# Gated compressed, selected, windowed and differential attention layer with projections and residual

A Trainium2 kernel in raw Bass, and a series of changes to it. Each change is traced through the code, then its result is given.

The kernel streams 92 weight chunks through four `raw` slots; ScalarE and VectorE split each projection chunk into the float32r parts `whi` and `wlo`, and TensorE forms three products per pair of parts into PSUM. The input projections, blocks 0 to 14, rotate through the `acc` banks (use 3 alone takes a bank of `S`) and feed rotary embedding, the attention units, the compressed branch and the gates, which use the banks of `S` and `O`. Chunks 76 to 91 multiply the mixed heads `mixT` by the output weights, and `residual` adds each output tile into `x_nat` before the final norm. Each engine has its own instruction stream, and counted semaphores order them: `acc_done` announces a finished bank, `acc_read` its release by VectorE or ScalarE, `chunk_used` and `hi_ready`/`lo_ready` the weight slots, and `mix_hi`/`mix_lo` the mixed heads.

## The inputs

The reference program's inputs, by name, type and shape:

~~~text
x: float32 [1, 256, 2048]
norm_w: float32 [1, 2048]
w_in: float32 [1, 2048, 7704]
cmp_pos: float32 [1, 32, 128]
cmp_k_w1: float32 [1, 4096, 512]
cmp_k_w2: float32 [1, 512, 128]
cmp_v_w1: float32 [1, 4096, 512]
cmp_v_w2: float32 [1, 512, 128]
lam_q1: float32 [1, 128]
lam_k1: float32 [1, 128]
lam_q2: float32 [1, 128]
lam_k2: float32 [1, 128]
subln_w: float32 [1, 256]
w_out: float32 [1, 2048, 2048]
final_norm_w: float32 [2048]
~~~

## The kernel

This version passes the check below. Parts that the changes do not touch are left out, as marked.

~~~python
from contextlib import ExitStack
import numpy as np
import concourse.bass as bass
from concourse import mybir
P = 128
D_MODEL, SEQ, HEAD = 2048, 256, 128
TT = SEQ // P
KT = D_MODEL // P
CH = 4
NB = 512
CMP_BLOCK, CMP_STRIDE, CMP_HIDDEN = 32, 16, 512
N_CMP = (SEQ - CMP_BLOCK) // CMP_STRIDE + 1
NC = 16
SCALE = float(HEAD) ** -0.5
NEG = -1e30
NORM_EPS, SUBLN_EPS = 1e-6, 1e-5
LAMBDA_INIT = 0.8 - 0.6
THETA = 10000.0
COLS = {}
_at = 0
for _n, _w in (("qa", 1024), ("kc", 256), ("vc", 256), ("ks", 256), ("vs", 256), ("kw", 256), ("vw", 256),
               ("gate", 24), ("za", 1024), ("qb", 1024), ("kb", 1024), ("vb", 1024), ("zb", 1024)):
    COLS[_n] = (_at, _w)
    _at += _w
N_GATE = 24
BLOCKS = [("kc", "vc"), ("ks", "kw"), ("vs", "vw"), ("qa", 0), ("qa", 1), ("qb", 0), ("kb", 0), ("qb", 1),
          ("kb", 1), ("vb", 0), ("vb", 1), ("za", 0), ("za", 1), ("zb", 0), ("zb", 1)]
N_IN = len(BLOCKS)
N_OUT = D_MODEL // NB
_in = [("in", b, j) for b in range(N_IN) for j in range(KT // CH)]
_cmp = [(w, 0, j) for w in ("ck", "cv") for j in range(CMP_BLOCK // CH)]
STREAM = _in[:9]
for _i in range(16):
    STREAM += ([_in[9 + _i]] if _i < 2 else [_in[8 + _i]] if _i > 2 else []) + [_cmp[_i]]
STREAM += _in[24:]
STREAM += [("out", n, j) for n in range(N_OUT) for j in range(KT // CH)]
N_CHUNKS = len(STREAM)
LAST = {s[:2]: c for c, s in enumerate(STREAM)}
HALVED = [c for c, s in enumerate(STREAM) if s[0] not in ("ck", "cv")]
PLACE = {c: i for i, c in enumerate(HALVED)}
ROPE = [0, 1, 3, 4, 5, 6, 7, 8]
HEADS_AT = {0: 7, 1: 9, 3: 24, 4: 32, 5: 42, 6: 46, 7: 50, 8: 54}
GATE_AT = 11
CMP_SCORES_AT = 42
UNIT_AT = [40, 44, 48, 52, 56, 60]
N_UNITS = len(UNIT_AT)
N_A = 4
K_END, V_END = LAST["ck", 0], LAST["cv", 0]
W_PIECES = [(0, i, 1) for i in range(4)] + [(c, i, 2) for c in (1, 2, 3) for i in (0, 2)]
X_PIECES = [(0, 1), (1, 3), (4, 4), (8, 4), (12, 4)]
WARM_UP = 44
RELOAD = 72
RAW, SPLIT = 4, 3
C_COS, C_SIN, C_ID, C_CADD, C_C01, C_SEL, C_HM, C_HALF = 0, 128, 256, 384, 416, 448, 480, 488
C_N = 492
def unit_a(u):
    return u // 2, 1 + u % 2
def program(nc, stream, w_gate, xT, x, norm_w, cmp_pos, ck_w2, cv_w2, lam, subln_w, final_w, consts, out):
    f32, f32r, bf16 = mybir.dt.float32, mybir.dt.float32r, mybir.dt.bfloat16
    ALU, ACT, AX = mybir.AluOpType, mybir.ActivationFunctionType, mybir.AxisListType
    with ExitStack() as ctx:
        base = (nc.sbuf_base + 31) // 32 * 32
        top = [base]
        def region(n):
            top[0] += n
            return top[0] - n
        def sb(name, shape, dt=f32, at=None):
            n = int(np.prod(shape[1:])) * (2 if dt == bf16 else 4)
            return nc.alloc_sbuf_tensor_at(name, shape, dt, offset=region((n + 31) // 32 * 32) if at is None else at)
        r_x = region(4 * TT * D_MODEL)
        x_nat = sb("x_nat", [P, TT, D_MODEL], at=r_x)
        pT_lo = sb("pT_lo", [P, 3, NB], f32r, at=r_x)
        va_lo = sb("va_lo", [P, TT, NB], f32r, at=r_x + 4 * 3 * NB)
        hT = [sb("hT_hi", [P, KT, SEQ], f32r), sb("hT_lo", [P, KT, SEQ], f32r)]
        raw = sb("raw", [P, RAW, CH * NB])
        whi = sb("whi", [P, SPLIT, CH * NB], f32r)
        wlo = sb("wlo", [P, SPLIT, CH * NB], f32r)
        r1, r2, r3 = region(32768), region(16384), region(8192)
        r_e, r_p = region(6144), region(6144)
        r_s = region(8192)
        stage = sb("stage", [P, TT, NB], at=r_s)
# ... lines 82 to 118 left out
        gwf = sb("gwf", [P, KT, N_GATE], at=r_e)
        gw = sb("gw", [P, KT * 64 + 64], f32r, at=r_e + 4 * KT * N_GATE)
        pT = sb("pT_hi", [P, 3, NB], f32r, at=r_p)
        junk = sb("junk", [P, 2, NB], at=r_p)
        kvcT = sb("kvcT", [P, 4, SEQ], at=r_p)
        assert top[0] <= nc.sbuf_usable_end, (top[0], nc.sbuf_usable_end)
        cos = const[:, C_COS:C_COS + 128].rearrange("p (t d) -> p t d", t=TT)
        sin = const[:, C_SIN:C_SIN + 128].rearrange("p (t d) -> p t d", t=TT)
        ident = const[:, C_ID:C_ID + 128]
        cadd = const[:, C_CADD:C_CADD + 32].rearrange("p (t n) -> p t n", t=TT)
        c01 = const[:, C_C01:C_C01 + 32].rearrange("p (t n) -> p t n", t=TT)
        sel4, sel2 = const[:, C_SEL:C_SEL + 32], const[0:64, C_SEL:C_SEL + N_GATE]
        headmask = const[:, C_HM:C_HM + 8]
        half = const[:, C_HALF:C_HALF + 4]
        ident16, mask16 = const16[:, 0:P], const16[:, P:2 * P]
        rstd, nrstd, ssq = small[:, 0:2], small[:, 2:4], small[:, 4:6]
        nmax, sums, coef = small[:, 6:14], small[:, 14:22], small[:, 22:30]
        nlam, lamd = small[:, 30:31], small[:, 32:34]
        ssb, rsb = small[:, 34:38], small[:, 38:42]
        ssy, rsy = small[:, 42:50], small[:, 50:52]
        ssyt = small[:, 52:54]
        posT = sb("posT", [P, CMP_BLOCK])
        cstat = sb("cstat", [P, 2, TT * 8])
        assert top[0] <= nc.sbuf_usable_end, (top[0], nc.sbuf_usable_end)
        def bank(name, n=1):
            return ctx.enter_context(nc.psum_tensor(name, [P, n, NB] if n > 1 else [P, NB], f32))
        acc = [bank(f"acc{i}") for i in range(3)]
        S = bank("S", 3)
        O = bank("O", 2)
        def acc_bank(n):
            return S[:, 0, :] if n == 3 else acc[n if n < 3 else (n - 4) % 3][:, :]
        def last_use(n):
            return None if n < 4 else n - 4 if n < 7 else n - 3
        def sem(name):
            return ctx.enter_context(nc.semaphore(name))
        raw_in = [sem(f"raw_in{i}") for i in range(RAW)]
        hi_ready, lo_ready = sem("hi_ready"), sem("lo_ready")
        chunk_used = sem("chunk_used")
        xT_in = [sem(f"xT_in{i}") for i in range(len(X_PIECES))]
        w_in = [sem(f"w_in{i}") for i in range(len(W_PIECES))]
        nw_in, x_in, const_in, subw_in, fw_in, w2_in, gw_in, lam_in = (
            sem(n) for n in ("nw_in", "x_in", "const_in", "subw_in", "fw_in", "w2_in", "gw_in", "lam_in"))
        h_hi, h_lo = sem("h_hi"), sem("h_lo")
        first_hi, first_lo = sem("first_hi"), sem("first_lo")
        x_squared, rstd_steps, tables = sem("x_squared"), sem("rstd_steps"), sem("tables")
        acc_done = sem("acc_done")
        acc_read = {"v": sem("acc_read_v"), "s": sem("acc_read_s")}
        rope_ready = sem("rope_ready")
        heads_turned, heads_taken = sem("heads_turned"), sem("heads_taken")
        mask_ready = sem("mask_ready")
        blk_zero, blk_sum = sem("blk_zero"), sem("blk_sum")
        hid_done, hid_taken, hid_turned, hid_act = (sem(n) for n in ("hid_done", "hid_taken", "hid_turned", "hid_act"))
        cmp_out, kcmp_ready, vbd_ready = sem("cmp_out"), sem("kcmp_ready"), sem("vbd_ready")
        gw_hi, gw_lo, g_done, g_taken, g_turned, g_exp = (
            sem(n) for n in ("gw_hi", "gw_lo", "g_done", "g_taken", "g_turned", "g_exp"))
        lam_sums, lam_exp = sem("lam_sums"), sem("lam_exp")
        scores_done, max_ready, exp_done, probs_ready = (
            sem(n) for n in ("scores_done", "max_ready", "exp_done", "probs_ready"))
        probs_turned, pT_hi_ready, pT_lo_ready, pv_done, o_taken = (
# ... lines 178 to 186 left out
        READERS = {b: "v" for b in range(N_IN + N_OUT)}
        READERS.update({0: "vs", 2: "sv", 9: "sv", 10: "sv", 11: "s", 12: "s", 13: "s", 14: "s"})
        def reads(engine, uses):
            return sum(engine in READERS[n // TT] for n in range(uses))
        def values(b, t):
            at = slice(0, NB) if b == 2 else slice((b - 9) * NB, (b - 8) * NB)
            return [m[:, t, at] for m in ((va, va_lo) if b == 2 else (vb, vb_lo))]
        def block_of(c):
            kind, b, _ = STREAM[c]
            return b if kind == "in" else N_IN + b
        def ends(c):
            return c in LAST.values()
        def wait_used(eng, c):
            if c in (K_END, V_END):
                eng.wait_ge(hid_done, 1 + (STREAM[c][0] == "cv"))
            elif ends(c):
                eng.wait_ge(acc_done, TT * (block_of(c) + 1))
            else:
                eng.wait_ge(chunk_used, sum(not ends(i) for i in range(c + 1)))
        def firsts(c, k):
            return sum(c2 < c or (c2 == c and k2 <= k) for c2, k2, n in W_PIECES if k2 + n < CH)
        block = ctx.enter_context(nc.Block())
        @block.sync
        def _(sp):
# ... lines 211 to 217 left out
            for c in range(RAW, N_CHUNKS):
                before = c - RAW
                if before in PLACE:
                    sp.wait_ge(hi_ready, PLACE[before] + 1)
                    sp.wait_ge(lo_ready, PLACE[before] + 1)
                else:
                    wait_used(sp, before)
                if c == RELOAD:
                    sp.wait_ge(pv_done, TT * N_UNITS)
                    sp.dma_start(x_nat[:, :, :], x.rearrange("(t p) d -> p t d", p=P)).then_inc(x_in, 16)
                sp.dma_start(raw[:, c % RAW, :], stream[c, :, :]).then_inc(raw_in[c % RAW], 16)
                if RAW < c <= RAW + TT:
                    t = c - RAW - 1
                    sp.dma_start(x_nat[:, t, :], x[t * P:(t + 1) * P, :]).then_inc(x_in, 16)
            for t in range(TT):
                for n in (1, 0, 2, 3):
                    if n:
                        sp.wait_ge(y_out_v, (N_OUT - 1) * t + n)
                    else:
                        sp.wait_ge(y_out_s, t + 1)
                    sp.dma_start(out[t * P:(t + 1) * P, n * NB:(n + 1) * NB], x_nat[:, t, n * NB:(n + 1) * NB])\
                        .then_inc(stored, 16)
            sp.wait_ge(stored, 16 * TT * N_OUT)
        @block.gpsimd
        def _(pool):
            def link(ins):
                link.n += 1
                ins.then_inc(pstep, 1)
                pool.wait_ge(pstep, link.n)
            link.n = 0
            pool.memset(const16[:, :], 0.0).then_inc(mask_ready, 1)
# ... lines 249 to 260 left out
            pool.wait_ge(rstd_steps, 1)
            pool.tensor_scalar(nrstd, rstd, -1.0, 0.0, ALU.mult, ALU.add).then_inc(rstd_steps, 1)
            def rope_sum(b):
                w = 2 * HEAD if b == 0 else NB
                for t in range(TT):
                    pool.wait_ge(acc_read["v"], reads("v", TT * b + t + 1))
                    pool.tensor_tensor(stage[:, t, 0:w], stage[:, t, 0:w], stage2[:, t, 0:w], ALU.add)\
                        .then_inc(rope_ready, 1)
            def head_norm(u):
                k = u - N_A
                f = (1.0 - LAMBDA_INIT) ** -2
                pool.wait_ge(ob_squared, 4 * (k + 1))
                if k:
                    pool.wait_ge(ob_ready, 4 * k)
                link(pool.tensor_scalar(rsb, ssb, f / (2 * HEAD), SUBLN_EPS * f, ALU.mult, ALU.add))
                pool.tensor_tensor(rsb, rsb, half, ALU.pow).then_inc(ob_rstd, 1)
# ... lines 277 to 281 left out
            for n in range(N_OUT - 1):
                for t in range(TT):
                    pool.wait_ge(acc_read["v"], reads("v", TT * (N_IN + n) + t + 1))
                    pool.wait_ge(y_squared, TT * n + t + 1)
                    y = x_nat[:, t, n * NB:(n + 1) * NB]
# ... lines 287 to 291 left out
        def _(act):
            act.dma_start(nw[:, :], norm_w).then_inc(nw_in, 16)
            def split_hi(c):
                n = PLACE[c]
                act.wait_ge(raw_in[c % RAW], 16 * (c // RAW))
                wait_used(act, HALVED[n - SPLIT])
                act.activation(whi[:, n % SPLIT, :], raw[:, c % RAW, :], ACT.Copy).then_inc(hi_ready, 1)
            def split_hi_piece(i):
                c, k, n = W_PIECES[i]
                act.wait_ge(w_in[i], 16)
                if c >= SPLIT and k == 0:
                    wait_used(act, c - SPLIT)
                act.activation(whi[:, c % SPLIT, k * NB:(k + n) * NB], raw[:, c, k * NB:(k + n) * NB], ACT.Copy)\
                    .then_inc(hi_ready if k + n == CH else first_hi, 1)
            def h_hi_piece(k):
                act.activation(hT[0][:, k, :], xTs[:, k, :], ACT.Copy, scale=nw[:, k:k + 1]).then_inc(h_hi, 1)
            def start(c):
                for k in range(CH * c, CH * (c + 1)):
                    for p, (k0, _) in enumerate(X_PIECES):
                        if k == k0:
                            act.wait_ge(xT_in[p], 16)
                    h_hi_piece(k)
                    for i, (c2, k2, _) in enumerate(W_PIECES):
                        if CH * c2 + k2 == k:
                            split_hi_piece(i)
            def use_done(b, t):
                act.wait_ge(acc_done, TT * b + t + 1)
                return acc_bank(TT * b + t)
            def take_vc():
                for t in range(TT):
                    a = use_done(0, t)
                    act.activation(stage[:, t, NB // 2:NB], a[:, NB // 2:NB], ACT.Copy, scale=rstd[:, t:t + 1])\
                        .then_inc(acc_read["s"], 1)
            def take_v(b, t):
                a = use_done(b, t)
                dst = values(b, t)[0]
                act.activation(dst, a[:, :], ACT.Copy, scale=rstd[:, t:t + 1]).then_inc(acc_read["s"], 1)
            def take_heads(b):
                n = ROPE.index(b)
                dst = {0: kvcT[:, :, :], 1: kaT[:, :, :], 3: qaT[:, 0:4, :], 4: qaT[:, 4:8, :], 5: qbT[:, 0:4, :],
                       6: kbT[:, 0:4, :], 7: qbT[:, 4:8, :], 8: kbT[:, 4:8, :]}[b]
                for t in range(TT):
                    act.wait_ge(heads_turned, TT * n + t + 1)
                    act.activation(dst[:, :, t * P:(t + 1) * P], S[:, 1 + t, :].rearrange("p (h q) -> p h q", h=4),
                                   ACT.Copy, scale=SCALE if b in (3, 4, 5, 7) else 1.0).then_inc(heads_taken, 1)
            def take_hid(k):
                act.wait_ge(hid_done, k + 1)
                if k:
                    act.wait_ge(hid_turned, k)
                act.activation(hid[:, :], O[:, k, :], ACT.Copy).then_inc(hid_taken, 1)
            def silu_hid(k):
                act.wait_ge(hid_turned, k + 1)
                src = O[:, 0, 0:4 * 2 * NC].rearrange("p (k g n) -> p k g n", k=4, g=2)
                if k == 0:
                    act.activation(hidT[:, :, :], O[:, 0, 0:4 * 2 * NC].rearrange("p (k n) -> p k n", k=4), ACT.Silu)\
                        .then_inc(hid_act, 1)
                else:
                    for g in range(2):
                        act.activation(hidT8[:, :, 4 * g:4 * g + 4, :],
                                       src[:, :, g:g + 1, :].to_broadcast([P, 4, 4, NC]), ACT.Silu).then_inc(hid_act, 1)
            def exps(u):
                for t in range(TT):
                    act.wait_ge(max_ready, TT * u + t + 1)
                    for i in range(4):
                        src = S[:, 0, i * P:(i + 1) * P] if t == 0 else \
                            S[:, 1 + i // 2, (i % 2) * SEQ:(i % 2 + 1) * SEQ]
                        act.activation((e0 if t == 0 else e1)[:, i, :], src, ACT.Exp,
                                       bias=nmax[:, 4 * t + i:4 * t + i + 1],
                                       accum_out=sums[:, 4 * t + i:4 * t + i + 1]).then_inc(exp_done, 1)
            def take_pT(u):
                w = NB if u < N_A else NB // 2
                if u:
                    act.wait_ge(pv_done, TT * u)
                for k in range(3):
                    act.wait_ge(probs_turned, 3 * u + k + 1)
                    act.activation(pT[:, k, 0:w], S[:, k, 0:w], ACT.Copy).then_inc(pT_hi_ready, 1)
            def take_oa(g):
                for t in range(TT):
                    act.wait_ge(pv_done, TT * (2 * g + 1) + t + 1)
                    act.activation(oaT[:, t, 4 * g:4 * g + 4, :], O[:, t, :].rearrange("p (h q) -> p h q", h=4),
                                   ACT.Copy).then_inc(o_taken, 1)
            def square_ob(u):
                for t in range(TT):
                    act.wait_ge(pv_done, TT * u + t + 1)
                    for h in range(2):
                        j = 2 * t + h
                        if u > N_A and j == 0:
                            act.wait_ge(ob_squared, 4 * (u - N_A))
                            act.wait_ge(ob_rstd, u - N_A)
                        act.activation(junk[:, t, h * SEQ:(h + 1) * SEQ], O[:, t, h * SEQ:(h + 1) * SEQ], ACT.Square,
                                       accum_out=ssb[:, j:j + 1]).then_inc(ob_squared, 1)
            def silu_z(b, t):
                k = b - 11
                a = use_done(b, t)
                if k:
                    act.wait_ge(z_turned, TT * (k - 1) + t + 1)
                act.activation(stage[:, t, :], a[:, :], ACT.Silu, scale=rstd[:, t:t + 1])\
                    .then_inc(acc_read["s"], 1)
            def mix_hi_part(b):
                k = b - 11
# ... lines 392 to 400 left out
            def square_y(n, t):
                act.wait_ge(acc_read["v"], reads("v", TT * (N_IN + n) + t + 1))
                if n:
                    act.wait_ge(y_squared, TT * (n - 1) + t + 1)
                else:
                    act.wait_ge(ob_squared, 8)
                act.activation(junk[:, t, :], x_nat[:, t, n * NB:(n + 1) * NB], ACT.Square,
                               accum_out=ssy[:, 4 * t + n:4 * t + n + 1]).then_inc(y_squared, 1)
# ... lines 409 to 413 left out
            def take(c, t):
                for b in (2, 9, 10):
                    if c == LAST["in", b]:
                        take_v(b, t)
                for b in range(11, N_IN):
                    if c == LAST["in", b]:
                        silu_z(b, t)
# ... lines 421 to 509 left out
            for t in range(TT):
                square_y(N_OUT - 1, t)
                act.wait_ge(y_rstd, t + 1)
                act.wait_ge(yw_ready, TT * (N_OUT - 2) + t + 1)
                act.activation(x_nat[:, t, 0:NB], x_nat[:, t, 0:NB], ACT.Copy, scale=rsy[:, t:t + 1]).then_inc(y_out_s, 1)
        @block.vector
        def _(dve):
            def link(ins):
                link.n += 1
                ins.then_inc(vstep, 1)
                dve.wait_ge(vstep, link.n)
            link.n = 0
            def split_lo(c):
                n = PLACE[c]
                dve.wait_ge(hi_ready, n + 1)
                dve.tensor_tensor(wlo[:, n % SPLIT, :], raw[:, c % RAW, :], whi[:, n % SPLIT, :].bitcast(f32), ALU.subtract)\
                    .then_inc(lo_ready, 1)
# ... lines 527 to 541 left out
            def use_done(b, t):
                dve.wait_ge(acc_done, TT * b + t + 1)
                return acc_bank(TT * b + t)
            def rope(b, t):
# ... lines 546 to 551 left out
                else:
                    dve.wait_ge(acc_read["s"], t + 1)
                a4 = a[:, 0:w].rearrange("p (h s d) -> p h s d", h=nh, s=2)
                s4 = stage2[:, t, 0:w].rearrange("p (h s d) -> p h s d", h=nh, s=2)
# ... lines 556 to 560 left out
                dve.tensor_tensor(s4[:, :, 1, :], a4[:, :, 0, :], s3, ALU.mult)\
                    .then_inc(acc_read["v"], 1)
            def maxes(u):
                for t in range(TT):
                    dve.wait_ge(scores_done, TT * u + t + 1)
                    dve.wait_ge(mask_ready, 3)
                    src = S[:, 0, :].rearrange("p (m k) -> p m k", m=4) if t == 0 else \
                        S[:, 1:3, :].rearrange("p b (m k) -> p (b m) k", m=2)
                    last = src[:, :, t * P:(t + 1) * P]
                    link(dve.tensor_tensor(last, last, mask16.unsqueeze(1).to_broadcast([P, 4, P]), ALU.add))
                    dve.tensor_reduce(nmax[:, 4 * t:4 * t + 4], src, AX.X, ALU.max, negate=True).then_inc(max_ready, 1)
            def take_v_lo(b, t):
                a = use_done(b, t)
                hi, lo = values(b, t)
                dve.wait_ge(acc_read["s"], reads("s", TT * b + t + 1))
                if b == 2:
                    dve.wait_ge(x_squared, TT)
                else:
                    dve.wait_ge(scores_done, TT * N_A)
                dve.scalar_tensor_tensor(lo, a[:, :], rstd[:, t:t + 1], hi.bitcast(f32), ALU.mult, ALU.subtract)\
                    .then_inc(acc_read["v"], 1)
            def take_pT_lo(u):
                w = NB if u < N_A else NB // 2
                if u:
                    dve.wait_ge(pv_done, TT * u)
                for k in range(3):
                    dve.wait_ge(pT_hi_ready, 3 * u + k + 1)
                    dve.tensor_tensor(pT_lo[:, k, 0:w], S[:, k, 0:w], pT[:, k, 0:w].bitcast(f32), ALU.subtract)\
                        .then_inc(pT_lo_ready, 1)
# ... lines 590 to 601 left out
            def weights_b(u):
# ... lines 603 to 606 left out
                for t in range(TT):
# ... lines 608 to 611 left out
                    for i in range(2):
                        dve.scalar_tensor_tensor(e[:, i, :], e[:, i, :], coef[:, 4 * t + i:4 * t + i + 1], e[:, 2 + i, :],
                                                 ALU.mult, ALU.add).then_inc(probs_ready, 1)
            def take_ob(u):
                k = u - N_A
                dve.wait_ge(subw_in, 16)
                dve.wait_ge(ob_rstd, k + 1)
                for t in range(TT):
                    for h in range(2):
                        j = 2 * t + h
                        dve.scalar_tensor_tensor(ob[:, t, (2 * k + h) * SEQ:(2 * k + h + 1) * SEQ],
                                                 O[:, t, h * SEQ:(h + 1) * SEQ], rsb[:, j:j + 1], subw[:, :],
                                                 ALU.mult, ALU.mult).then_inc(ob_ready, 1)
            def gate_ob(b):
                k = b - 13
                dve.wait_ge(ob_ready, 8)
                for t in range(TT):
                    dve.wait_ge(acc_read["s"], reads("s", TT * b + t + 1))
                    dve.tensor_tensor(stage[:, t, :], stage[:, t, :], ob[:, t, k * NB:(k + 1) * NB], ALU.mult)\
                        .then_inc(zb_ready, 1)
            def mix_a(b):
                k = b - 11
                for t in range(TT):
                    dve.wait_ge(z_turned, TT * k + t + 1)
                    if k:
                        dve.wait_ge(mix_hi, TT * (k - 1) + t + 1)
                    dve.wait_ge(o_taken, TT * (k + 1))
                    dve.tensor_tensor(stage2[:, t, :].rearrange("p (h q) -> p h q", h=4),
                                      oaT[:, t, 4 * k:4 * k + 4, :], S[:, t, :].rearrange("p (h q) -> p h q", h=4),
                                      ALU.mult).then_inc(mix_f, 1)
            def mix_lo_part(b):
                k = b - 11
                for t in range(TT):
                    hi, lo = (m[:, 4 * (k % 2):4 * (k % 2) + 4, t * P:(t + 1) * P] for m in mixT[k // 2])
                    src = stage2[:, t, :] if k < 2 else S[:, t, :]
                    dve.wait_ge(mix_hi, TT * k + t + 1)
                    dve.tensor_tensor(lo, src.rearrange("p (h q) -> p h q", h=4), hi.bitcast(f32), ALU.subtract)\
                        .then_inc(mix_lo, 1)
            def residual(n, t):
                a = use_done(N_IN + n, t)
                y = x_nat[:, t, n * NB:(n + 1) * NB]
                dve.tensor_tensor(y, a[:, :], y, ALU.add).then_inc(acc_read["v"], 1)
            def take(c, t):
                for b in ROPE[1:]:
                    if c == LAST["in", b]:
                        rope(b, t)
                for b in (2, 9, 10):
                    if c == LAST["in", b]:
                        take_v_lo(b, t)
                for n in range(N_OUT - 1):
                    if c == LAST["out", n]:
                        residual(n, t)
            start(0)
            start(1)
            for c in range(N_CHUNKS):
                take(c - 1, 1)
                for u in range(N_UNITS):
                    if c == UNIT_AT[u] + 4:
                        take_pT_lo(u)
                if c == 6:
                    dve.wait_ge(rstd_steps, 2)
                    dve.wait_ge(const_in, 32)
                    for t in range(TT):
                        for tab in (cos, sin):
                            dve.tensor_scalar(tab[:, t, :], tab[:, t, :], rstd[:, t:t + 1], None, ALU.mult)\
                                .then_inc(tables, 1)
                    dve.wait_ge(tables, 2 * TT)
                    for t in range(TT):
                        rope(0, t)
                if c + 2 < 4:
# ... lines 682 to 686 left out
                if c == 8:
                    dve.wait_ge(heads_taken, TT)
                    dve.wait_ge(blk_zero, 2)
                    for k, w in enumerate(("ck", "cv")):
                        src = bass.AP(kvcT, kvcT[:, 2 * k:2 * k + 2, :].offset,
                                      [list(kvcT[:, :, :].ap[0]), [1, CMP_BLOCK], [SEQ, 2], [CMP_STRIDE, N_CMP]])
                        dve.tensor_tensor(blkf[w][:, :, :, 0:N_CMP], src,
                                          posT[:, :].unsqueeze(2).unsqueeze(3).to_broadcast([P, CMP_BLOCK, 2, N_CMP]),
                                          ALU.add).then_inc(blk_sum, 1)
                if c == 10:
                    g3 = gw[:, 0:KT * 64].rearrange("p (k j) -> p k j", k=KT)
# ... lines 698 to 700 left out
                if c == 11:
                    dve.wait_ge(lam_in, 16)
                    lv = lamv[:, :, :].rearrange("p (m s) d -> p m s d", m=2)
                    link(dve.tensor_tensor(lamp[:, :, :], lv[:, :, 0, :], lv[:, :, 1, :], ALU.mult))
                    dve.tensor_reduce(lamd, lamp[:, :, :], AX.X, ALU.add).then_inc(lam_sums, 1)
                if c == GATE_AT + 3:
                    dve.wait_ge(g_exp, TT)
# ... lines 708 to 711 left out
                if c == CMP_SCORES_AT + 1:
                    cst = cs[:, :, :, :].rearrange("p t h n -> p (t h) n")
                    dve.wait_ge(cs_done, TT)
                    for t in range(TT):
                        dve.tensor_tensor(cs[:, t, :, :], S[:, 0, t * P:(t + 1) * P].rearrange("p (h n) -> p h n", h=8),
                                          cadd[:, t:t + 1, :].to_broadcast([P, 8, NC]), ALU.add).then_inc(cs_masked, 1)
                    dve.wait_ge(cs_masked, TT)
                    link(dve.tensor_reduce(cstat[:, 0, :], cst[:, :, 0:N_CMP], AX.X, ALU.max))
# ... lines 720 to 724 left out
                if c == CMP_SCORES_AT + 3:
# ... lines 726 to 730 left out
                    g0 = gate[:, :, :].rearrange("p t (h b) -> p t h b", b=3)[:, :, :, 0]
                    link(dve.tensor_tensor(c3, c3, g0, ALU.mult))
                    for t in range(TT):
                        last = dve.tensor_tensor(ce[:, t, :, :], ce[:, t, :, :], c01[:, t:t + 1, :].to_broadcast([P, 8, NC]),
                                                 ALU.mult)
                    link(last)
                    dve.tensor_tensor(cet, cet, cstat[:, 1, :].unsqueeze(2).to_broadcast([P, TT * 8, NC]), ALU.mult)\
                        .then_inc(pc_ready, 1)
                for u in range(N_UNITS):
                    if c == UNIT_AT[u] + 1:
                        maxes(u)
                    if c == UNIT_AT[u] + 2:
                        (weights if u < N_A else weights_b)(u)
                for u in range(N_A, N_UNITS):
                    if c == UNIT_AT[u] + 5:
                        take_ob(u)
                for b in (11, 12):
                    if c == LAST["in", b] + 3:
                        mix_a(b)
                        mix_lo_part(b)
                for b in (13, 14):
                    if c == LAST["in", b] + 1:
                        gate_ob(b)
                    if c == LAST["in", b] + (2 if b == 14 else 3):
                        mix_lo_part(b)
                take(c, 0)
            n = N_OUT - 1
            dve.wait_ge(fw_in, 16)
            for t in range(TT):
                residual(n, t)
                dve.wait_ge(y_squared, TT * n + t + 1)
                ss = ssy[:, N_OUT * t:N_OUT * (t + 1)]
                dve.tensor_scalar(ss, ss, 1.0 / D_MODEL, NORM_EPS, ALU.mult, ALU.add, accum_out=ssyt[:, t:t + 1])\
                    .then_inc(y_sum, 1)
                y = x_nat[:, t, n * NB:(n + 1) * NB]
                link(dve.tensor_tensor(y, y, fw[:, n * NB:(n + 1) * NB], ALU.mult))
                dve.wait_ge(yw_ready, TT * (N_OUT - 2) + t + 1)
                dve.wait_ge(y_rstd, t + 1)
                for n2 in range(1, N_OUT):
                    y = x_nat[:, t, n2 * NB:(n2 + 1) * NB]
                    dve.tensor_scalar(y, y, rsy[:, t:t + 1], None, ALU.mult).then_inc(y_out_v, 1)
        @block.tensor
        def _(pe):
            turned = {"heads": 0, "units": 0, "pT": 0}
            def products(c, tiles=(0, 1), after_tile=None):
                kind, _, j = STREAM[c]
                b = block_of(c)
                if c < 4:
                    return first_products(c)
                s = PLACE[c] % SPLIT
                pe.wait_ge(hi_ready, PLACE[c] + 1)
                pe.wait_ge(lo_ready, PLACE[c] + 1)
                if kind == "out":
                    pe.wait_ge(mix_hi, TT * (j + 1))
                    pe.wait_ge(mix_lo, TT * (j + 1))
                for t in tiles:
                    n = TT * b + t
                    if j == 0 and last_use(n) is not None:
                        for e in READERS[last_use(n) // TT]:
                            pe.wait_ge(acc_read[e], reads(e, last_use(n) + 1))
                    for i in range(CH):
                        k = CH * j + i
                        if kind == "in":
                            xh, xl = (h[:, k, t * P:(t + 1) * P] for h in hT)
                        else:
                            xh, xl = (m[:, k % 8, t * P:(t + 1) * P] for m in mixT[k // 8])
                        wh, wl = whi[:, s, i * NB:(i + 1) * NB], wlo[:, s, i * NB:(i + 1) * NB]
                        pe.matmul(acc_bank(n), xh, wh, start=k == 0, stop=False)
                        pe.matmul(acc_bank(n), xh, wl, start=False, stop=False)
                        last = pe.matmul(acc_bank(n), xl, wh, start=False, stop=k == KT - 1)
                    if k == KT - 1:
                        last.then_inc(acc_done, 1)
                    elif t == tiles[-1]:
                        last.then_inc(chunk_used, 1)
                    if after_tile:
                        after_tile(t)
            def first_products(c):
                for i in range(CH):
                    k = CH * c + i
                    pe.wait_ge(h_hi, k + 1)
                    pe.wait_ge(h_lo, k + 1)
                    for c2, k2, n in W_PIECES:
                        if (c2, k2) == (c, i):
                            last = k2 + n == CH
                            pe.wait_ge(hi_ready if last else first_hi, c + 1 if last else firsts(c, k2))
                            pe.wait_ge(lo_ready if last else first_lo, c + 1 if last else firsts(c, k2))
                    wh, wl = (w[:, c % SPLIT, i * NB:(i + 1) * NB] for w in (whi, wlo))
                    for t in range(TT):
                        xh, xl = (h[:, k, t * P:(t + 1) * P] for h in hT)
                        pe.matmul(acc_bank(t), xh, wh, start=k == 0, stop=False)
                        pe.matmul(acc_bank(t), xh, wl, start=False, stop=False)
                        mm = pe.matmul(acc_bank(t), xl, wh, start=False, stop=k == KT - 1)
                        if k == KT - 1:
                            mm.then_inc(acc_done, 1)
                if not ends(c):
                    mm.then_inc(chunk_used, 1)
            def products_cmp(c):
                kind, _, j = STREAM[c]
                k = 0 if kind == "ck" else 1
                pe.wait_ge(raw_in[c % RAW], 16 * (c // RAW))
                if j == 0:
                    pe.wait_ge(blk_sum, k + 1)
                for i in range(CH):
                    last = pe.matmul(O[32 * i:32 * (i + 1), k, :],
                                     blkf[kind][:, CH * j + i, :, :].rearrange("p g n -> p (g n)"),
                                     raw[:, c % RAW, i * NB:(i + 1) * NB], start=j == 0, stop=j == CMP_BLOCK // CH - 1,
                                     tile_position=(0, 32 * i))
                last.then_inc(hid_done if ends(c) else chunk_used, 1)
            def banks_free():
                if turned["heads"]:
                    pe.wait_ge(heads_taken, turned["heads"])
                if turned["units"]:
                    pe.wait_ge(exp_done, 8 * turned["units"])
                if turned["pT"]:
                    pe.wait_ge(pT_lo_ready, 3 * turned["pT"])
            def turn_heads(b):
# ... lines 847 to 850 left out
                for t in range(TT):
                    pe.wait_ge(rope_ready, TT * n + t + 1)
                    if b == 0:
                        pe.wait_ge(acc_read["s"], t + 1)
                    for h in range(4):
                        last = pe.transpose(S[:, 1 + t, h * P:(h + 1) * P], stage[:, t, h * P:(h + 1) * P], ident)
                    last.then_inc(heads_turned, 1)
                turned["heads"] = TT * (n + 1)
            def gate_products():
                pe.wait_ge(gw_lo, 1)
                pe.wait_ge(acc_read["v"], reads("v", 4))
                n = 0
                for k in range(KT):
                    for h in hT:
                        last = pe.matmul(S[:, 0, 0:SEQ], gw[:, k * 64:k * 64 + P], h[:, k, :],
                                         start=n == 0, stop=n == 2 * KT - 1)
                        n += 1
                last.then_inc(g_done, 1)
            def turn_gates():
                pe.wait_ge(g_taken, 1)
                banks_free()
                for t in range(TT):
                    last = pe.matmul(S[:, 1, 32 * t:32 * t + N_GATE], gT[:, t * P:(t + 1) * P], sel2,
                                     start=True, stop=True)
                last.then_inc(g_turned, 1)
            def turn_hid(k):
                pe.wait_ge(hid_taken, k + 1)
                if k:
                    pe.wait_ge(kcmp_ready, 1)
                for j in range(4):
                    last = pe.matmul(O[:, 0, j * 32:(j + 1) * 32], hid[:, j * P:(j + 1) * P], sel4, start=True, stop=True)
                last.then_inc(hid_turned, 1)
            def cmp_keys():
                pe.wait_ge(hid_act, 1)
                pe.wait_ge(w2_in, 32)
                for j in range(4):
                    last = pe.matmul(O[:, 0, P:P + 2 * NC], w2["ck"][:, j, :], hidT[:, j, :], start=j == 0, stop=j == 3)
                last.then_inc(cmp_out, 1)
            def cmp_values():
                pe.wait_ge(hid_act, 3)
                for j in range(4):
                    last = pe.matmul(O[:, 0, P:2 * P], hidT8[:, j, :, :].rearrange("p h n -> p (h n)"), w2["cv"][:, j, :],
                                     start=j == 0, stop=j == 3)
                last.then_inc(cmp_out, 1)
            def cmp_scores(t):
                if t == 0:
                    banks_free()
                    pe.wait_ge(kcmp_ready, 1)
                for h in range(8):
                    last = pe.matmul(S[:, 0, (8 * t + h) * NC:(8 * t + h + 1) * NC], qaT[:, h, t * P:(t + 1) * P],
                                     kcmpT[:, (h // 4) * NC:(h // 4 + 1) * NC], start=True, stop=True)
                last.then_inc(cs_done, 1)
            def turn_cmp():
                banks_free()
                pe.wait_ge(pc_ready, 1)
                for t in range(TT):
                    last = pe.transpose(S[:, 0, t * P:(t + 1) * P], ce[:, t, :, :].rearrange("p h n -> p (h n)"), ident)
                last.then_inc(pc_turned, 1)
# ... lines 909 to 923 left out
            def turn_probs(u):
# ... lines 925 to 931 left out
                for k, (t, kt) in enumerate(((0, 0), (1, 0), (1, 1))):
                    n = 4 if a else 2
                    pe.wait_ge(probs_ready, before + n * (t + 1))
                    e = e0 if t == 0 else e1
                    for i in range(n):
# ... lines 937 to 939 left out
            def pv_a(u):
                g, br = unit_a(u)
                first, lastu = u % 2 == 0, u % 2 == 1
                if u == 0:
                    pe.wait_ge(vbd_ready, 1)
                    pe.wait_ge(acc_read["v"], reads("v", TT * 3))
                if u == 2:
                    pe.wait_ge(o_taken, TT)
# ... lines 948 to 960 left out
            def pv_b(u):
                k = u - N_A
                if k == 0:
                    pe.wait_ge(o_taken, 2 * TT)
                    pe.wait_ge(acc_read["v"], reads("v", TT * 10))
                else:
                    pe.wait_ge(ob_ready, 4 * k)
                    pe.wait_ge(acc_read["v"], reads("v", TT * 11))
                for t in range(TT):
                    pe.wait_ge(pT_lo_ready, 3 * u + (1 if t == 0 else 3))
# ... lines 971 to 979 left out
            def turn_z(b):
# ... lines 981 to 984 left out
                if k == 3:
                    pe.wait_ge(mix_hi, TT * k)
                    pe.wait_ge(mix_lo, TT * k)
                for t in range(TT):
                    if k < 2:
                        pe.wait_ge(acc_read["s"], reads("s", TT * b + t + 1))
                    else:
                        pe.wait_ge(zb_ready, TT * (k - 2) + t + 1)
# ... lines 993 to 1034 left out
def _tables():
# ... lines 1036 to 1048 left out
    c[:, C_SEL:C_SEL + 32] = np.tile(np.eye(32, dtype=f), (4, 1))
# ... lines 1050 to 1052 left out
def kernel(x, norm_w, w_in, cmp_pos, cmp_k_w1, cmp_k_w2, cmp_v_w1, cmp_v_w2, lam_q1, lam_k1, lam_q2, lam_k2,
# ... lines 1054 to 1058 left out
    def cols(name, part=None):
        at, w = COLS[name]
        return w_in[:, at:at + w] if part is None else w_in[:, at + part * NB:at + (part + 1) * NB]
    def chunks(w):
        return w.reshape(-1, CH, P, NB).transpose(0, 2, 1, 3).reshape(-1, P, CH * NB)
# ... lines 1064 to 1083 left out
    args = [nc.dram_tensor(n, v.shape, mybir.dt.from_np(v.dtype), kind="ExternalInput").ap() for n, v in arrays.items()]
    res = nc.dram_tensor("result", (SEQ, D_MODEL), mybir.dt.float32, kind="ExternalOutput").ap()
# ... lines 1086 to 1089 left out
~~~

## The check

Each version is built for the chip and then run in the instruction-level simulator with its race detector on. The run must end, and the outputs must be finite and agree with the reference within bounds. A version can fail by a data race (a PSUM bank conflict among them), a semaphore race, a deadlock, NaN or inf, wrong values, a read of memory that it has not written, or a refusal by the build. The simulator fills memory that was never written with NaN and refuses most reads of bytes that still belong to an earlier tile.

## Change 1, to the kernel above

This one passes the check and is taken as given; a later change starts from it.

~~~diff
--- before.py
+++ after.py
@@ -804,6 +804,30 @@
                         last.then_inc(chunk_used, 1)
                     if after_tile:
                         after_tile(t)
+            def products_in_halves(c):
+                _, _, j = STREAM[c]
+                b, s = block_of(c), PLACE[c] % SPLIT
+                if j == 0:
+                    for t in range(TT):
+                        before = last_use(TT * b + t)
+                        for e in READERS[before // TT]:
+                            pe.wait_ge(acc_read[e], reads(e, before + 1))
+                for swap in range(2):
+                    pairs = ((0, 0), (1, 1)) if swap == 0 else ((1, 0), (0, 1))
+                    for i in range(CH):
+                        k = CH * j + i
+                        for w, lo in ((whi, 0), (wlo, 0), (whi, 1)):
+                            for r, t in pairs:
+                                rows = slice(64 * r, 64 * (r + 1))
+                                end = swap == 1 and k == KT - 1 and lo == 1
+                                mm = pe.matmul(acc_bank(TT * b + t), mixT[k // 8][lo][rows, k % 8, t * P:(t + 1) * P],
+                                               w[rows, s, i * NB:(i + 1) * NB],
+                                               start=swap == 0 and k == 0 and w is whi and lo == 0, stop=end,
+                                               tile_position=(64 * r, 0))
+                                if end:
+                                    mm.then_inc(acc_done, 1)
+                if not ends(c):
+                    mm.then_inc(chunk_used, 1)
             def first_products(c):
                 for i in range(CH):
                     k = CH * c + i
~~~

## Change 2, on top of change 1

~~~diff
--- before.py
+++ after.py
@@ -51,6 +51,7 @@
 WARM_UP = 44
 RELOAD = 72
 RAW, SPLIT = 4, 3
+HALVES = range(77, N_CHUNKS - SPLIT)
 C_COS, C_SIN, C_ID, C_CADD, C_C01, C_SEL, C_HM, C_HALF = 0, 128, 256, 384, 416, 448, 480, 488
 C_N = 492
 def unit_a(u):
@@ -146,7 +147,12 @@
         S = bank("S", 3)
         O = bank("O", 2)
         def acc_bank(n):
+            if n >= TT * N_IN:
+                return out_banks(n // TT - N_IN, n % TT)[0]
             return S[:, 0, :] if n == 3 else acc[n if n < 3 else (n - 4) % 3][:, :]
+        def out_banks(n, t):
+            return ((acc[2][:, :], O[:, 0, :]), (acc[0][:, :], acc[1][:, :]))[t] if n % 2 == 0 else \
+                ((S[:, 0, :], S[:, 2, :]), (S[:, 1, :], O[:, 1, :]))[t]
         def last_use(n):
             return None if n < 4 else n - 4 if n < 7 else n - 3
         def sem(name):
@@ -650,7 +656,15 @@
             def residual(n, t):
                 a = use_done(N_IN + n, t)
                 y = x_nat[:, t, n * NB:(n + 1) * NB]
+                if n < N_OUT - 1:
+                    link(dve.tensor_tensor(y, out_banks(n, t)[1], y, ALU.add))
                 dve.tensor_tensor(y, a[:, :], y, ALU.add).then_inc(acc_read["v"], 1)
+            def add_lower():
+                wait_used(dve, HALVES[-1])
+                for t in range(TT):
+                    y = x_nat[:, t, (N_OUT - 1) * NB:N_OUT * NB]
+                    last = dve.tensor_tensor(y, out_banks(N_OUT - 1, t)[1], y, ALU.add)
+                link(last)
             def take(c, t):
                 for b in ROPE[1:]:
                     if c == LAST["in", b]:
@@ -755,6 +769,7 @@
                         mix_lo_part(b)
                 take(c, 0)
             n = N_OUT - 1
+            add_lower()
             dve.wait_ge(fw_in, 16)
             for t in range(TT):
                 residual(n, t)
@@ -783,6 +798,8 @@
                 if kind == "out":
                     pe.wait_ge(mix_hi, TT * (j + 1))
                     pe.wait_ge(mix_lo, TT * (j + 1))
+                if c in HALVES:
+                    return products_in_halves(c)
                 for t in tiles:
                     n = TT * b + t
                     if j == 0 and last_use(n) is not None:
~~~

The change gives each output tile two banks through out_banks, adds both in residual and add_lower, and routes chunks in HALVES to the existing products_in_halves. Two things are to be checked: whether out_banks(n, t)[1] holds its output tile's partial sum when residual or add_lower reads it, and whether the last_use waits cover the last readers of the banks acc_bank now returns.

products_in_halves, from the version it starts from, writes only acc_bank(TT * b + t), which is now out_banks(n, t)[0]. No output matmul writes out_banks(n, t)[1], so residual and add_lower would add what attention or the gates left in those banks. That is a fault, but the first such read waits for acc_done of block 0, given in chunk 79.

For n = 32, last_use gives 29, an acc bank, while the output goes to S[:, 0, :]. Its reader mix_lo_part is covered by chunk 79's wait for mix_lo >= 8. Blocks 2 and 3 wait for acc_read["v"] 24 to 27, past the residuals of their banks.

Chunk 77, the first in HALVES, meets the swap earlier. Of its 24 first-pass matmuls, the 23rd takes rows 0:64 into acc[2] for k = 7; the 24th goes to acc[0]; the 25th, pair (1, 0), takes rows 64:128 into acc[2] for k = 4. By the Trainium skill's TensorE page, distinct row groups run concurrently. No wait separates the two writes of acc[2], so they race.

Verdict: it fails with a data race.

Result: the version failed with a data race.

~~~text
PsumBankConflict: PSUM bank conflict (core 0): PE WRITE(acc2) and the earlier PE WRITE(acc2) both use PSUM bank 2, partitions 0-31, and nothing orders them: the earlier instruction is PE instruction #1955 and engine PE is only synchronized with PE instructions through #1900. PSUM collision: two Tensor Engine matmuls from different row tiles (stationary operands at SBUF partitions 0 and 64, tiling mode 64x128) write the same PSUM bank quadrant (partitions 0-127 and 0-127) without ordering. The PE array runs different row tiles of one tiling mode concurrently; on trn2 this is NRT error 1004 (PSUM_COLLISION) at 4 or more fp32 columns per matmul and silently wrong sums at 1-2 columns. Order the two with a semaphore wait, or put them on different banks. (neuron-cc's scheduler fences such pairs, in a pass concourse does not run; Tile serializes the accesses to each PSUM bank.)
[cut]
~~~

## Change 3, to the kernel above

~~~diff
--- before.py
+++ after.py
@@ -51,6 +51,7 @@
 WARM_UP = 44
 RELOAD = 72
 RAW, SPLIT = 4, 3
+HALVES = range(77, N_CHUNKS - SPLIT)
 C_COS, C_SIN, C_ID, C_CADD, C_C01, C_SEL, C_HM, C_HALF = 0, 128, 256, 384, 416, 448, 480, 488
 C_N = 492
 def unit_a(u):
@@ -146,7 +147,12 @@
         S = bank("S", 3)
         O = bank("O", 2)
         def acc_bank(n):
+            if n >= TT * N_IN:
+                return out_banks(n // TT - N_IN, n % TT)[0]
             return S[:, 0, :] if n == 3 else acc[n if n < 3 else (n - 4) % 3][:, :]
+        def out_banks(n, t):
+            return ((acc[2][:, :], O[:, 0, :]), (acc[0][:, :], acc[1][:, :]))[t] if n % 2 == 0 else \
+                ((S[:, 0, :], S[:, 2, :]), (S[:, 1, :], O[:, 1, :]))[t]
         def last_use(n):
             return None if n < 4 else n - 4 if n < 7 else n - 3
         def sem(name):
@@ -650,7 +656,15 @@
             def residual(n, t):
                 a = use_done(N_IN + n, t)
                 y = x_nat[:, t, n * NB:(n + 1) * NB]
+                if n < N_OUT - 1:
+                    link(dve.tensor_tensor(y, out_banks(n, t)[1], y, ALU.add))
                 dve.tensor_tensor(y, a[:, :], y, ALU.add).then_inc(acc_read["v"], 1)
+            def add_lower():
+                wait_used(dve, HALVES[-1])
+                for t in range(TT):
+                    y = x_nat[:, t, (N_OUT - 1) * NB:N_OUT * NB]
+                    last = dve.tensor_tensor(y, out_banks(N_OUT - 1, t)[1], y, ALU.add)
+                link(last)
             def take(c, t):
                 for b in ROPE[1:]:
                     if c == LAST["in", b]:
@@ -755,6 +769,7 @@
                         mix_lo_part(b)
                 take(c, 0)
             n = N_OUT - 1
+            add_lower()
             dve.wait_ge(fw_in, 16)
             for t in range(TT):
                 residual(n, t)
@@ -783,6 +798,8 @@
                 if kind == "out":
                     pe.wait_ge(mix_hi, TT * (j + 1))
                     pe.wait_ge(mix_lo, TT * (j + 1))
+                if c in HALVES:
+                    return products_in_halves(c)
                 for t in tiles:
                     n = TT * b + t
                     if j == 0 and last_use(n) is not None:
@@ -804,6 +821,31 @@
                         last.then_inc(chunk_used, 1)
                     if after_tile:
                         after_tile(t)
+            def products_in_halves(c):
+                _, o, j = STREAM[c]
+                b, s = block_of(c), PLACE[c] % SPLIT
+                if c == HALVES[0]:
+                    pe.wait_ge(ob_ready, 8)
+                    pe.wait_ge(acc_read["s"], reads("s", TT * N_IN))
+                elif j == 0 and o == 1:
+                    pe.wait_ge(mix_lo, TT * 4)
+                elif j == 0:
+                    pe.wait_ge(acc_read["v"], reads("v", TT * (b - 1)))
+                for t in range(TT):
+                    for i in range(CH):
+                        k = CH * j + i
+                        for w, lo in ((whi, 0), (wlo, 0), (whi, 1)):
+                            for r in range(2):
+                                rows = slice(64 * r, 64 * (r + 1))
+                                first = w is whi and lo == 0 and (i == 0 and (j == 0 or c == HALVES[0] and r == 1))
+                                end = lo == 1 and (k == KT - 1 or r == 1 and c == HALVES[-1] and i == CH - 1)
+                                mm = pe.matmul(out_banks(o, t)[r], mixT[k // 8][lo][rows, k % 8, t * P:(t + 1) * P],
+                                               w[rows, s, i * NB:(i + 1) * NB], start=first, stop=end,
+                                               tile_position=(64 * r, 0))
+                    if ends(c):
+                        mm.then_inc(acc_done, 1)
+                    if t == TT - 1 and not ends(c):
+                        mm.then_inc(chunk_used, 1)
             def first_products(c):
                 for i in range(CH):
                     k = CH * c + i
~~~

The change computes the chunks in HALVES as 64-row matmuls accumulating in two out_banks per tile, which residual and add_lower add into x_nat. Two things are to be checked: whether the waits on ob_ready, acc_read and mix_lo cover every last reader of the banks in O, S and acc, and whether start falls exactly on each bank's first contribution, including at HALVES[0].

Chunk 77 waits for ob_ready >= 8, which follows both take_ob calls and, through ob_rstd, square_ob, so both banks of O are free. It also waits for acc_read["s"] >= reads("s", 30) = 16, the last silu_z on acc[1]. Chunk 80 takes S and O[:, 1, :]; mix_lo >= 8 follows mix_lo_part(14), and pv_b's pT_lo_ready wait covered S[:, 2, :]. Chunks 84 and 88 wait for acc_read["v"] 24 and 26, after residual(0, 1) and residual(1, 1), whose increment follows both adds.

Chunk 76 starts acc[2] and acc[0] in products. At c = 77, j = 1, only r == 1 starts, opening O[:, 0, :] and acc[1]; r == 0 adds to chunk 76. Later blocks start both banks at j == 0. Chunk 88 leaves S[:, 2, :] and O[:, 1, :] complete for add_lower, which waits for its chunk_used.

Rows 0:64 always write entry 0 and rows 64:128 entry 1, so row tiles never share a bank. Matmuls end in program order (the Trainium skill's TensorE page), so one acc_done on the last covers both.

Verdict: it passes the check.

Result: the version passed the check.

## Change 4, to the kernel above

~~~diff
--- before.py
+++ after.py
@@ -49,6 +49,7 @@
 W_PIECES = [(0, i, 1) for i in range(4)] + [(c, i, 2) for c in (1, 2, 3) for i in (0, 2)]
 X_PIECES = [(0, 1), (1, 3), (4, 4), (8, 4), (12, 4)]
 WARM_UP = 44
+HALVES = range(77, 90)
 RELOAD = 72
 RAW, SPLIT = 4, 3
 C_COS, C_SIN, C_ID, C_CADD, C_C01, C_SEL, C_HM, C_HALF = 0, 128, 256, 384, 416, 448, 480, 488
@@ -146,7 +147,12 @@
         S = bank("S", 3)
         O = bank("O", 2)
         def acc_bank(n):
+            if n >= TT * N_IN:
+                return out_banks(n // TT - N_IN, n % TT)[0]
             return S[:, 0, :] if n == 3 else acc[n if n < 3 else (n - 4) % 3][:, :]
+        def out_banks(n, t):
+            return ((acc[2][:, :], O[:, 0, :]), (acc[0][:, :], acc[1][:, :]))[t] if n % 2 == 0 else \
+                ((S[:, 0, :], S[:, 2, :]), (S[:, 1, :], O[:, 1, :]))[t]
         def last_use(n):
             return None if n < 4 else n - 4 if n < 7 else n - 3
         def sem(name):
~~~

The change defines HALVES and makes acc_bank take output accumulators from the first entry of out_banks, so odd output blocks use S[:, 0, :] and S[:, 1, :]. Two things are to be checked: whether earlier readers of S, such as mix_lo_part, are awaited before an output matmul writes there, and whether the unchanged last_use waits cover the previous residual on each reused bank.

The first entries of out_banks are acc[2] and acc[0] for blocks 0 and 2, and S[:, 0, :] and S[:, 1, :] for blocks 1 and 3. mix_lo_part(13) and mix_lo_part(14) read S[:, t, :] and bring mix_lo to 8; the last one first waits for mix_hi >= 8. Chunk 79 has j = 3, so products waits there for mix_hi and mix_lo >= TT * 4 = 8. Chunk 80, the first to write S for an output, follows it in STREAM, so those reads are over.

Block 0 needs last_use 27 and 28, which are users of acc[2] and acc[0] as before the change. In block 2, n = 34 waits for reads("v", 32) = 24: 22 from blocks 0 to 10 plus residual(0, 0) and residual(0, 1). That frees acc[2], and n = 35 waits for 25, past acc[0]'s reader.

In block 3, n = 36 waits for 26, after residual(1, 0) and residual(1, 1) on S. n = 37 waits for 27, residual(2, 0), whose acc_done of 35 comes from chunk 87, ahead of chunk 88. Every reused bank is released and no wait looks forward.

Verdict: it passes the check.

Result: the version passed the check.
